# A change to a kernel

A Trainium2 kernel in Tile for eight cores. Each change is traced through the code before it is run; then its result is given, and at the end why.

## The inputs

From the reference program:

~~~python
D_MODEL = 1024
BATCH = 1
SEQ = 512
DEPTH = 1
HEAD_DIM = 64
HEADS_PER_GROUP = 4
ATTN_PAIRS = ((128, 1), (512, 4), (2048, 16))
N_GROUPS = 3
N_ATTN_HEADS = N_GROUPS * HEADS_PER_GROUP
ATTN_WIDTH = N_ATTN_HEADS * HEAD_DIM
ATTN_OUT_WIDTH = HEADS_PER_GROUP * HEAD_DIM
ATTN_BLOCK = 128
ALIBI_MAX_EXP = 8.0
CONF_WIDTH = 768
CONF_KERNEL = 31
SC_WIDTH = 768
SC_KERNEL = 3
N_BRANCHES = 3
D_FF = 2816
FFN_KERNEL = 3
NORM_EPS = 1e-6
IN_WIDTHS = (ATTN_WIDTH, ATTN_WIDTH, ATTN_WIDTH, CONF_WIDTH, CONF_WIDTH, SC_WIDTH, SC_WIDTH, SC_WIDTH, N_BRANCHES * D_MODEL)
IN_WIDTH = 3 * ATTN_WIDTH + 2 * CONF_WIDTH + 3 * SC_WIDTH + N_BRANCHES * D_MODEL
kernel_name = 'hybrid_dilated_attn_conformer_shortconv_block'
_first_inputs = setup_float32
_narrow_inputs = setup_float32
~~~

The reference program's inputs, by name, type and shape, before any split over the cores:

~~~text
x: bfloat16 [1, 512, 1024]
norm1_g: bfloat16 [1, 1024]
w_in: bfloat16 [1, 1024, 9216]
conf_dw_w: bfloat16 [1, 31, 768]
conf_dw_b: bfloat16 [1, 768]
conf_ln_g: bfloat16 [1, 768]
conf_ln_b: bfloat16 [1, 768]
w_conf_out: bfloat16 [1, 768, 1024]
sc_dw_w: bfloat16 [1, 3, 768]
w_sc_out: bfloat16 [1, 768, 1024]
w_attn_out: bfloat16 [1, 256, 1024]
w_o: bfloat16 [1, 1024, 1024]
norm2_g: bfloat16 [1, 1024]
w_up: bfloat16 [1, 1024, 5632]
ffn_dw_w: bfloat16 [1, 3, 5632]
w_down: bfloat16 [1, 2816, 1024]
final_g: bfloat16 [1024]
~~~

## The kernel

This version passes the check below.

~~~python
from concourse import mybir, bass
from concourse.libnrt import PhysicalAddress, get_dma_mask_from_physical, logical_to_physical_core_id
from concourse.kernels.custom_comms.mesh import tile_mesh_allgather_device, tile_mesh_alltoall_device
BF = mybir.dt.bfloat16
F32 = mybir.dt.float32
I32 = mybir.dt.int32
ALU = mybir.AluOpType
ACT = mybir.ActivationFunctionType
AX = mybir.AxisListType
G = [list(range(8))]
ALL8 = ("core_a", "core_b", "hbm")
BIG = -1.0e30
EPS = 1e-6
def input_shard_spec():
    return {
        "conf_dw_w": (None, None, ALL8),
        "conf_dw_b": (None, ALL8),
        "sc_dw_w": (None, None, ALL8),
    }
def kernel(tc, ins, outs):
    nc = tc.nc
    pid = nc.partition_id()
    hd = pid // 2
    par = pid % 2
    x, w_in = ins["x"], ins["w_in"]
    with (
        tc.tile_pool(name="wt", bufs=1) as wp,
        tc.tile_pool(name="cst", bufs=1) as cp,
        tc.tile_pool(name="act", bufs=1) as ap,
        tc.tile_pool(name="wk", bufs=2) as wk,
        tc.psum_pool(name="ps", bufs=1) as ps,
        tc.manual_schedule(engines={mybir.EngineType.PE, mybir.EngineType.DVE, mybir.EngineType.Activation}),
    ):
        def mmt(shape=(128, 512), dt=F32):
            return ps.tile(list(shape), dt, name="mm", tag="mm", bufs=4)
        def tpt(shape, dt=BF):
            return ps.tile(list(shape), dt, name="tp", tag="tp", bufs=2)
        def smt(shape, dt=F32):
            return ps.tile(list(shape), dt, name="sm", tag="sm", bufs=2)
        xv = x[0].rearrange("(j r) d -> r j d", r=16)
        xt = []
        sv = cp.tile([52, 96], BF, name="sv")
        nc.gpsimd.memset(sv[:], 0.0)
        g1r = cp.tile([8, 128], BF, name="g1r")
        for t in range(4):
            xx = ap.tile([128, 1024], BF, name="xt%d" % t)
            nc.sync.dma_start(out=xx[:], in_=xv[4 * t : 4 * t + 4])
            xt.append(xx)
            if t == 1:
                nc.sync.dma_start(out=g1r[:], in_=ins["norm1_g"][0].rearrange("(r c) -> r c", c=128))
        wq = wp.tile([128, 8, 9, 64], BF, name="wq", offset=0)
        wc = wp.tile([128, 8, 3, 128], BF, name="wc", offset=9216)
        wx = wp.tile([128, 8, 96], BF, name="wx", offset=15360)
        wg = wp.tile([128, 8, 384], BF, name="wg", offset=16896)
        def wcols(dst, col, n):
            nc.sync.dma_start(out=dst, in_=w_in[0, :, bass.ds(col, n)].rearrange("(k p) c -> p k c", p=128))
        def load_pair(i, col):
            wcols(wc[:, :, i, 0:96], pid * 96 + col, 96)
            wcols(wc[:, :, i, 96:128], pid * 96 + (3840 + 32 * i), 32)
        load_pair(0, 3072)
        load_pair(1, 2304)
        for o, i in (
            (sv[0:31], ins["conf_dw_w"][0]),
            (sv[32:35], ins["sc_dw_w"][0]),
            (sv[35:36], ins["conf_dw_b"][:, :]),
            (sv[36:44], ins["conf_ln_g"][0].rearrange("(r c) -> r c", c=96)),
            (sv[44:52], ins["conf_ln_b"][0].rearrange("(r c) -> r c", c=96)),
        ):
            nc.sync.dma_start(out=o, in_=i)
        wcols(wq[:, :, 3, :], hd * 64 + 256 * 3, 64)
        wcols(wq[:, :, 4, :], hd * 64 + 256 * 4, 64)
        for i in (0, 1, 2, 5, 6, 7, 8):
            wcols(wq[:, :, i, :], hd * 64 + 256 * i, 64)
        load_pair(2, 4608)
        wcols(wx[:], pid * 96 + 5376, 96)
        for kh in range(4):
            nc.sync.dma_start(
                out=wg[:, 2 * kh : 2 * kh + 2],
                in_=w_in[0, 256 * kh : 256 * kh + 256, bass.ds(pid * 384 + 6144, 384)].rearrange("(k p) n -> p k n", p=128),
            )
        FCH = [(0, 128), (128, 128), (256, 96)]
        wso = wp.tile([96, 8, 1024], BF, name="wso", offset=31232)
        sov = ins["w_sc_out"][0].rearrange("(r c) n -> c r n", c=96)
        for r in range(8):
            nc.sync.dma_start(out=wso[:, r], in_=sov[:, r])
        wao = wp.tile([64, 4, 1024], BF, name="wao", offset=23040)
        aov = ins["w_attn_out"][0].rearrange("(h d) n -> d h n", d=64)
        for r in range(0, 4, 2):
            nc.sync.dma_start(out=wao[:, r : r + 2], in_=aov[:, r : r + 2])
        wco = wp.tile([96, 8, 1024], BF, name="wco", offset=47616)
        cov = ins["w_conf_out"][0].rearrange("(r c) n -> c r n", c=96)
        for r in range(8):
            nc.sync.dma_start(out=wco[:, r], in_=cov[:, r])
        xo = ap.tile([64, 1024], BF, name="xo")
        nc.sync.dma_start(out=xo[:], in_=xv[bass.ds(pid * 2, 2)])
        woo = wp.tile([128, 8, 1024], BF, name="woo", offset=64000)
        oov = ins["w_o"][0].rearrange("(k p) n -> p k n", p=128)
        wu = wp.tile([128, 8, 2, 352], BF, name="wu", offset=80384)
        gfb = cp.tile([128, 512], BF, name="gfb")
        sw = cp.tile([34, 128], BF, name="sw")
        nc.gpsimd.memset(sw[:], 0.0)
        for hf in range(2):
            nc.sync.dma_start(out=gfb[hf * 64 : hf * 64 + 64, :], in_=ins["final_g"][hf * 512 : hf * 512 + 512].partition_broadcast(64))
        nc.sync.dma_start(out=sw[8:16], in_=ins["norm2_g"][0].rearrange("(r c) -> r c", c=128))
        fdw = ins["ffn_dw_w"][0]
        for hv in range(2):
            for ci, (c0, cn) in enumerate(FCH):
                r0 = 16 + (hv * 3 + ci) * 3
                nc.sync.dma_start(out=sw[r0 : r0 + 3, 0:cn], in_=fdw[:, bass.ds(pid * 352 + hv * 2816 + c0, cn)])
        wdv = ins["w_down"][0].rearrange("(r c) n -> c r n", c=352)
        wd = [wp.tile([cn, 8, 1024], BF, name="wd%d" % ci, offset=(31232, 47616, 0)[ci]) for ci, (c0, cn) in enumerate(FCH)]
        def load_wd(ci, rr, hf=None):
            c0, cn = FCH[ci]
            cs = slice(0, 1024) if hf is None else slice(512 * hf, 512 * hf + 512)
            nc.sync.dma_start(out=wd[ci][:, rr, cs], in_=wdv[c0 : c0 + cn, rr, cs])
        epst = cp.tile([128, 2], F32, name="epst")
        nc.vector.memset(epst[:, 0:1], EPS)
        nc.vector.memset(epst[:, 1:2], 4 * EPS)
        tabw = cp.tile([128, 1], F32, name="tabw")
        nc.scalar.activation(tabw[:], epst[:, 0:1], ACT.Sqrt)
        stb = cp.tile([128, 4, 3], F32, name="stb")
        for h in range(4):
            for g in range(3):
                nc.gpsimd.memset(stb[:, h, g : g + 1], -(2.0 ** (-8.0 * (4 * g + h + 1) / 12.0)))
        ptb = cp.tile([128, 2], F32, name="ptb")
        nc.gpsimd.memset(ptb[:, 0:1], 0.0)
        nc.gpsimd.memset(ptb[:, 1:2], 1.0)
        idb = cp.tile([128, 128], BF, name="idb")
        nc.gpsimd.memset(idb[:], 0.0)
        nc.gpsimd.affine_select(out=idb[:], in_=idb[:], compare_op=ALU.not_equal, fill=1.0, base=0, pattern=[[-1, 128]], channel_multiplier=1)
        tqi = cp.tile([128, 1], I32, name="tqi")
        for a in range(4):
            nc.gpsimd.iota(tqi[32 * a : 32 * a + 32, :], pattern=[[0, 1]], base=4 * a, channel_multiplier=16)
        nki = wk.tile([128, 512], I32, name="nki", tag="f2k", bufs=10)
        nc.gpsimd.iota(nki[:], pattern=[[-1, 16], [-16, 32]], base=0, channel_multiplier=0)
        nk1i = cp.tile([128, 128], I32, name="nk1i")
        nc.gpsimd.iota(nk1i[:], pattern=[[-4, 4], [-16, 32]], base=0, channel_multiplier=0)
        m2 = cp.tile([128, 128], F32, name="m2")
        nc.gpsimd.memset(m2[:], BIG)
        for a in range(4):
            nc.gpsimd.memset(m2[32 * a : 32 * a + 32, 32 * a : 32 * a + 32], 0.0)
        onesb = cp.tile([128, 128], BF, name="onesb")
        nc.vector.memset(onesb[:], 1.0)
        warm = cp.tile([128, 512], BF, name="warm")
        nc.vector.memset(warm[:], 0.0)
        X3 = [ap.tile([128, 544], BF, name="X3%d" % c) for c in range(3)]
        for c in range(3):
            nc.vector.memset(X3[c][:], 0.0)
        nsl = cp.tile([128, 3], F32, name="nsl")
        nc.vector.tensor_copy(out=nsl[:], in_=stb[:, bass.ds(hd, 1), :].rearrange("p a g -> p (a g)"))
        pv = cp.tile([128, 1], F32, name="pv")
        nc.vector.tensor_copy(out=pv[:], in_=ptb[:, bass.ds(par, 1)])
        tq = cp.tile([128, 1], F32, name="tq")
        bq = cp.tile([128, 2, 2], F32, name="bq")
        nk = wk.tile([128, 512], F32, name="nk", tag="f2k", bufs=10)
        eB = cp.tile([128, 32], BF, name="eB")
        id2 = cp.tile([64, 64], BF, name="id2")
        g1T = cp.tile([128, 8], F32, name="g1T")
        B0 = [cp.tile([128, 512], F32, name="B%d" % e) for e in range(2)]
        B12 = cp.tile([128, 256], F32, name="B12")
        bdm = {}
        def bias_sq(e):
            mk = wk.tile([128, 512], F32, name="bm%d" % e, tag="f2k", bufs=10)
            nc.scalar.activation(mk[:], nk[:], ACT.Square, bias=bq[:, e, 0:1])
            bdm[e] = mk
        def bias0(e):
            mk = bdm[e]
            d = wk.tile([128, 512], F32, name="bd%d" % e, tag="f2k", bufs=10)
            nc.scalar.activation(d[:], nk[:], ACT.Identity, scale=nsl[:, 0:1], bias=bq[:, e, 1:2])
            nc.gpsimd.tensor_scalar(out=mk[:], in0=mk[:], scalar1=4160.0, scalar2=BIG, op0=ALU.is_gt, op1=ALU.mult)
            nc.gpsimd.tensor_tensor(out=B0[e][:], in0=d[:], in1=mk[:], op=ALU.add)
        def bias12():
            d1 = cp.tile([128, 128], F32, name="d1")
            m1 = cp.tile([128, 128], F32, name="m1")
            nc.vector.tensor_copy(out=d1[:], in_=nk1i[:])
            nc.vector.tensor_scalar(out=d1[:], in0=d1[:], scalar1=tq[:], scalar2=None, op0=ALU.add)
            nc.vector.tensor_scalar(out=m1[:], in0=d1[:], scalar1=0.0, scalar2=BIG, op0=ALU.is_lt, op1=ALU.mult)
            nc.vector.tensor_tensor(out=m2[:], in0=m2[:], in1=m1[:], op=ALU.add)
            nc.vector.scalar_tensor_tensor(out=B12[:, 0:128], in0=d1[:], scalar=nsl[:, 1:2], in1=m1[:], op0=ALU.mult, op1=ALU.add)
            nc.vector.scalar_tensor_tensor(out=B12[:, 128:256], in0=d1[:], scalar=nsl[:, 2:3], in1=m2[:], op0=ALU.mult, op1=ALU.add)
        def keep_warm(n):
            o = smt([128, 512])
            for _ in range(n):
                nc.tensor.matmul(o[:], onesb[:], warm[:], start=True, stop=True)
        keep_warm(8)
        svT = cp.tile([96, 52], F32, name="svT")
        cB = cp.tile([128, 3, 8], BF, name="cB")
        dB = cp.tile([128, 3, 8, 32], BF, name="dB")
        hT = ap.tile([128, 8, 512], BF, name="hT", tag="big8")
        hTp = ap.tile([128, 8, 2, 4, 32], BF, name="hTp")
        hv6 = hT[:].rearrange("p k (a e q j) -> p k a e q j", a=4, e=2, q=2)
        g1b = g1T[:].unsqueeze(2).to_broadcast([128, 8, 128])
        tps = []
        pg = mmt()
        pa = mmt()
        def norm_evac(t):
            tp, tq2 = tps[t]
            ts = slice(t * 128, t * 128 + 128)
            nc.vector.tensor_tensor(out=hT[:, 0 : 8 - len(tq2), ts], in0=tp[:], in1=g1b[:, 0 : 8 - len(tq2)], op=ALU.mult)
            for i, q in enumerate(tq2):
                k = 5 + i
                nc.scalar.activation(hT[:, k, ts], q, ACT.Copy, scale=g1T[:, k : k + 1])
            for e in range(2):
                nc.gpsimd.tensor_copy(
                    out=hTp[:, :, e, t, :],
                    in_=hv6[:, :, t, e, bass.ds(par, 1), :].rearrange("p k q j -> p k (q j)"),
                )
        def cproj(t, only=None):
            ts = slice(t * 128, t * 128 + 128)
            for o, i in ((pg, 0), (pa, 1)):
                if only is None or only == i:
                    for k in range(8):
                        nc.tensor.matmul(o[:, ts], wc[:, k, i, :], hT[:, k, ts], start=(k == 0), stop=(k == 7))
        def norm_scale(t):
            sq = wk.tile([128, 1024], BF, name="sq", tag="f2k", bufs=10)
            ss = wk.tile([128, 1], F32, name="ss", bufs=4)
            nc.scalar.activation(sq[:], xt[t][:], ACT.Square, accum_out=ss[:])
            rs = wk.tile([128, 1], F32, name="rs", bufs=4)
            nc.scalar.activation(rs[:], ss[:], ACT.Sqrt, scale=1.0 / 1024, bias=epst[:, 0:1])
            nc.vector.reciprocal(rs[:], rs[:])
            xs = wk.tile([128, 1024], BF, name="xs", bufs=3)
            nc.vector.tensor_scalar(out=xs[:], in0=xt[t][:], scalar1=rs[:], scalar2=None, op0=ALU.mult)
            return xs
        def norm_transpose(xs):
            if len(tps) < 2:
                tp = tpt([128, 8, 128])
                tq2 = []
            else:
                tp = tpt([128, 5, 128])
                tB = mmt([128, 3, 128], BF)
                tq2 = [tB[:, i] for i in range(3)]
            tps.append((tp, tq2))
            for k in range(8):
                nc.tensor.transpose(tp[:, k, :] if k < 8 - len(tq2) else tq2[k - 5], xs[:, k * 128 : (k + 1) * 128], idb[:])
        xs0 = norm_scale(0)
        tp = smt([128, 8], BF)
        nc.tensor.transpose(tp[:], g1r[:], idb[0:8, 0:8])
        nc.vector.tensor_copy(out=g1T[:], in_=tp[:])
        norm_transpose(xs0)
        keep_warm(2)
        xs1 = norm_scale(1)
        norm_evac(0)
        norm_transpose(xs1)
        keep_warm(2)
        xs2 = norm_scale(2)
        norm_evac(1)
        cproj(0, 0)
        norm_transpose(xs2)
        cproj(0, 1)
        cproj(1, 0)
        norm_transpose(norm_scale(3))
        nc.scalar.activation(tabw[:], epst[:, 0:1], ACT.Tanh)
        cproj(1, 1)
        norm_evac(2)
        sp = tpt([128, 128])
        nc.tensor.transpose(sp[0:96, 0:52], sv[:], idb[0:52, 0:52])
        norm_evac(3)
        nc.vector.tensor_copy(out=tq[:], in_=tqi[:])
        tqp = cp.tile([128, 1], F32, name="tqp")
        nc.vector.tensor_tensor(out=tqp[:], in0=tq[:], in1=pv[:], op=ALU.add)
        for e in range(2):
            nc.vector.tensor_scalar(out=bq[:, e, 0:1], in0=tqp[:], scalar1=2.0 * e - 64.0, scalar2=None, op0=ALU.add)
            nc.vector.tensor_scalar(out=bq[:, e, 1:2], in0=tqp[:], scalar1=2.0 * e, scalar2=nsl[:, 0:1], op0=ALU.add, op1=ALU.mult)
        nc.vector.tensor_copy(out=nk[:], in_=nki[:])
        bias_sq(0)
        bias0(0)
        eA = cp.tile([128, 64], BF, name="eA")
        nc.vector.tensor_tensor(out=eA[:], in0=idb[:, 0:64], in1=idb[:, 64:128], op=ALU.add)
        nc.vector.tensor_tensor(out=eB[:], in0=eA[:, 0:32], in1=eA[:, 32:64], op=ALU.add)
        nc.vector.tensor_copy(out=svT[:], in_=sp[0:96, 0:52])
        bias12()
        cproj(2)
        cBp = smt([128, 3, 8])
        for c in range(3):
            for s in range(4):
                nc.tensor.matmul(
                    cBp[32 * s : 32 * s + 32, c, :], sv[0:52, 32 * c : 32 * c + 32], idb[0:52, s : s + 29 : 4], start=True, stop=True
                )
        cproj(3)
        nc.vector.tensor_scalar(out=cB[:], in0=cBp[:], scalar1=0.5, scalar2=None, op0=ALU.mult)
        hTp3 = hTp[:].rearrange("p k e a j -> p k (e a j)")
        def proj(o, w):
            for k in range(8):
                nc.tensor.matmul(o[:], w[:, k], hT[:, k, :], start=(k == 0), stop=(k == 7))
        sB = ap.tile([96, 512], F32, name="sB")
        th = wk.tile([96, 512], F32, name="th", tag="f2k", bufs=10)
        nc.scalar.activation(th[:], pg[0:96], ACT.Tanh, scale=0.5)
        nc.scalar.copy(sB[0:32], pg[96:128])
        for c in range(3):
            cs = slice(32 * c, 32 * c + 32)
            nc.vector.scalar_tensor_tensor(
                out=X3[c][0:32, 30:542].rearrange("p (j r) -> p r j", r=16),
                in0=th[cs].rearrange("p (r j) -> p r j", r=16), scalar=1.0,
                in1=pa[cs].rearrange("p (r j) -> p r j", r=16), op0=ALU.add, op1=ALU.mult,
            )
        for c in range(3):
            for s, cpy in ((1, nc.vector.tensor_copy), (2, nc.vector.tensor_copy), (3, nc.gpsimd.tensor_copy if c == 0 else nc.vector.tensor_copy)):
                cpy(out=X3[c][32 * s : 32 * s + 32, 0:540], in_=X3[c][0:32, s : s + 540])
        nc.vector.tensor_tensor(
            out=dB[:].rearrange("p c m o -> p (c m) o"),
            in0=eB[:].unsqueeze(1).to_broadcast([128, 24, 32]),
            in1=cB[:].rearrange("p c m -> p (c m)").unsqueeze(2).to_broadcast([128, 24, 32]), op=ALU.mult,
        )
        nc.vector.tensor_scalar(out=id2[:], in0=idb[0:64, 0:64], scalar1=2.0, scalar2=None, op0=ALU.mult)
        pk0 = mmt([128, 512])
        pk1 = mmt([128, 512])
        for k in range(8):
            nc.tensor.matmul(pk0[0:64, :], wq[:, k, 3, :], hT[:, k, :], start=(k == 0), stop=(k == 7))
            nc.tensor.matmul(pk1[64:128, 0:256], wq[:, k, 4, :], hTp3[:, k, :], start=(k == 0), stop=(k == 7))
        k0 = ap.tile([64, 512], BF, name="k0")
        nc.scalar.copy(k0[:], pk0[0:64, :])
        k1 = ap.tile([64, 256], BF, name="k1")
        nc.scalar.copy(k1[:], pk1[64:128, 0:256])
        pq = mmt([128, 256])
        for k in range(8):
            nc.tensor.matmul(pq[:], wq[:, k, 0:2, :], hTp3[:, k, :], start=(k == 0), stop=(k == 7))
        q0 = ap.tile([64, 256], BF, name="q0")
        nc.scalar.copy(q0[:], pq[0:64, :])
        q1 = ap.tile([64, 256], BF, name="q1")
        nc.scalar.copy(q1[:], pq[64:128, :])
        nc.scalar.copy(sB[32:64], pa[96:128])
        pq2 = mmt([128, 256])
        for k in range(8):
            nc.tensor.matmul(pq2[0:64, :], wq[:, k, 2, :], hTp3[:, k, :], start=(k == 0), stop=(k == 7))
            nc.tensor.matmul(pq2[64:128, :], wq[:, k, 5, :], hTp3[:, k, :], start=(k == 0), stop=(k == 7))
        q2 = ap.tile([64, 256], BF, name="q2")
        nc.scalar.copy(q2[:], pq2[0:64, :])
        k2 = ap.tile([64, 256], BF, name="k2")
        nc.scalar.copy(k2[:], pq2[64:128, :])
        bias_sq(1)
        bias0(1)
        pairm = cp.tile([128, 128], F32, name="pairm")
        idf = cp.tile([128, 128], F32, name="idf")
        nc.gpsimd.tensor_copy(out=idf[:], in_=idb[:])
        nc.gpsimd.tensor_tensor(out=pairm[:, 0:64], in0=idf[:, 0:64], in1=idf[:, 64:128], op=ALU.add)
        nc.gpsimd.tensor_copy(out=pairm[:, 64:128], in_=pairm[:, 0:64])
        pns = []
        def scores(e):
            es = slice(e * 128, e * 128 + 128)
            sA = smt([128, 512])
            nc.tensor.matmul(sA[:], q0[:, es], k0[:], start=True, stop=True)
            sB = smt([128, 256])
            nc.tensor.matmul(sB[:, 0:128], q1[:, es], k1[:, es], start=True, stop=True)
            nc.tensor.matmul(sB[:, 128:256], q2[:, es], k2[:, es], start=True, stop=True)
            sb = wk.tile([128, 768], F32, name="sb")
            nc.vector.scalar_tensor_tensor(out=sb[:, 0:512], in0=sA[:], scalar=0.125, in1=B0[e][:], op0=ALU.mult, op1=ALU.add)
            nc.vector.scalar_tensor_tensor(out=sb[:, 512:768], in0=sB[:], scalar=0.125, in1=B12[:], op0=ALU.mult, op1=ALU.add)
            nm = wk.tile([128, 1], F32, name="nm")
            nc.vector.reduce_max(nm[:], sb[:], axis=AX.X, negate=True)
            return sb, nm
        def expo(sb, nm):
            pr = wk.tile([128, 768], BF, name="pr")
            ls = wk.tile([128, 1], F32, name="ls")
            nc.scalar.activation(pr[:], sb[:], ACT.Exp, bias=nm[:], accum_out=ls[:])
            return pr, ls
        def softnorm(pr, ls):
            rl = wk.tile([128, 1], F32, name="rl")
            nc.vector.reciprocal(rl[:], ls[:])
            pn = wk.tile([128, 768], BF, name="pn")
            nc.vector.tensor_scalar(out=pn[:], in0=pr[:], scalar1=rl[:], scalar2=None, op0=ALU.mult)
            return pn
        oT = ap.tile([64, 8, 32], BF, name="oT")
        oTv = oT[:].rearrange("d (a e) j -> d a e j", e=2)
        def pvmul(e, pn):
            tp = tpt([128, 6, 128])
            for c in range(6):
                nc.tensor.transpose(tp[:, c, :], pn[:, c * 128 : c * 128 + 128], idb[:])
            pT = wk.tile([128, 6, 128], BF, name="pT")
            nc.vector.tensor_copy(out=pT[:], in_=tp[:])
            return pT
        def pvout(e, pT):
            po = smt([64, 128])
            for c in range(6):
                vv = v0[:, c, :] if c < 4 else v12[:, e, (c - 4) * 64 : (c - 4) * 64 + 64]
                nc.tensor.matmul(po[:], vv, pT[:, c, :], start=(c == 0), stop=(c == 5))
            nc.scalar.copy(oTv[:, :, e, :], po[:].rearrange("d (a j) -> d a j", a=4))
        pv0 = mmt([128, 4, 64])
        for c in range(4):
            for k in range(8):
                nc.tensor.matmul(pv0[:, c, :], hT[:, k, c * 128 : c * 128 + 128], wq[:, k, 6, :], start=(k == 0), stop=(k == 7))
        v0 = ap.tile([128, 4, 64], BF, name="v0")
        nc.scalar.copy(v0[:], pv0[:])
        sp0 = scores(0)
        cps = mmt([96, 512])
        for m in range(8):
            for c in range(3):
                nc.tensor.matmul(
                    cps[32 * c : 32 * c + 32, :], dB[:, c, m, :], X3[c][:, 4 * m : 4 * m + 512], start=(m == 0), stop=(m == 7)
                )
        ysb = ap.tile([96, 8, 64], BF, name="ysb")
        nc.scalar.activation(
            ysb[:].rearrange("p s t -> p (s t)").rearrange("p (r j) -> p r j", r=16),
            cps[:].rearrange("p (j r) -> p r j", r=16), ACT.Identity, bias=svT[:, 35:36],
        )
        yR = ap.tile([96, 8, 64], BF, name="yR")
        tile_mesh_alltoall_device(tc, yR[:], ysb[:], replica_groups=G)
        pv1 = mmt([128, 2, 128])
        for e in range(2):
            for k in range(8):
                nc.tensor.matmul(pv1[:, e, :], hTp3[:, k, e * 128 : e * 128 + 128], wq[:, k, 7:9, :], start=(k == 0), stop=(k == 7))
        v12 = ap.tile([128, 2, 128], BF, name="v12")
        nc.scalar.copy(v12[:], pv1[:])
        sp0 = expo(*sp0)
        sp1 = scores(1)
        pn0 = softnorm(*sp0)
        sp1 = expo(*sp1)
        pc = mmt()
        proj(pc, wc[:, :, 2, :])
        csb = wk.tile([96, 512], F32, name="csb", tag="f2k", bufs=10)
        nc.scalar.copy(csb[:], pc[0:96])
        nc.scalar.copy(sB[64:96], pc[96:128])
        nc.scalar.activation(tabw[:], epst[:, 0:1], ACT.Sqrt)
        px = mmt([96, 512])
        proj(px, wx)
        pn1 = softnorm(*sp1)
        sin_ = ap.tile([96, 2 + 512], BF, name="sin_")
        nc.vector.memset(sin_[:, 0:2], 0.0)
        nc.vector.tensor_tensor(
            out=sin_[:, 2:514].rearrange("p (j r) -> p r j", r=16),
            in0=csb[:].rearrange("p (r j) -> p r j", r=16),
            in1=px[:].rearrange("p (r j) -> p r j", r=16), op=ALU.mult,
        )
        pT0 = pvmul(0, pn0)
        s1 = wk.tile([96, 512], F32, name="s1", tag="f2k", bufs=10)
        s2 = wk.tile([96, 512], F32, name="s2", tag="f2k", bufs=10)
        nc.vector.tensor_scalar(out=s1[:], in0=sin_[:, 2:514], scalar1=svT[:, 34:35], scalar2=None, op0=ALU.mult)
        pT1 = pvmul(1, pn1)
        nc.vector.scalar_tensor_tensor(out=s2[:], in0=sin_[:, 1:513], scalar=svT[:, 33:34], in1=s1[:], op0=ALU.mult, op1=ALU.add)
        pm = smt([96, 64])
        for r in range(8):
            nc.tensor.matmul(pm[:], onesb[0:96, 0:96], yR[:, r, :], start=(r == 0), stop=(r == 7))
        yc = wk.tile([96, 8, 64], F32, name="yc", tag="f2k", bufs=10)
        nc.vector.scalar_tensor_tensor(
            out=yc[:], in0=pm[:].unsqueeze(1).to_broadcast([96, 8, 64]), scalar=-1.0 / 768, in1=yR[:], op0=ALU.mult, op1=ALU.add
        )
        ysq = ap.tile([96, 8, 64], BF, name="ysq")
        nc.scalar.activation(ysq[:], yc[:], ACT.Square)
        nc.vector.scalar_tensor_tensor(out=s1[:], in0=sin_[:, 0:512], scalar=svT[:, 32:33], in1=s2[:], op0=ALU.mult, op1=ALU.add)
        ssb = ap.tile([96, 8, 64], BF, name="ssb")
        nc.vector.tensor_tensor(
            out=ssb[:].rearrange("p s t -> p (s t)").rearrange("p (r j) -> p r j", r=16),
            in0=s1[:].rearrange("p (j r) -> p r j", r=16),
            in1=sB[:].rearrange("p (r j) -> p r j", r=16), op=ALU.mult,
        )
        oR = ap.tile([64, 8, 32], BF, name="oR")
        sR = ap.tile([96, 8, 64], BF, name="sR")
        gR = ap.tile([128, 8, 3, 64], BF, name="gR")
        for r in range(8):
            for hf in range(2):
                nc.sync.dma_start(out=woo[:, r, 512 * hf : 512 * hf + 512], in_=oov[:, r, 512 * hf : 512 * hf + 512])
        for kh in range(4):
            for hv in range(2):
                nc.sync.dma_start(
                    out=wu[:, 2 * kh : 2 * kh + 2, hv, :],
                    in_=ins["w_up"][0, 256 * kh : 256 * kh + 256, bass.ds(pid * 352 + hv * 2816, 352)].rearrange("(k p) n -> p k n", p=128),
                )
        for rr in range(4):
            load_wd(2, rr)
        gsb = ap.tile([128, 3, 512], BF, name="gsb")
        def gate(i):
            o = mmt()
            for k in range(8):
                nc.tensor.matmul(o[:], wg[:, k, i * 128 : i * 128 + 128], hT[:, k, :], start=(k == 0), stop=(k == 7))
            return o
        def gate_act(i, o):
            nc.scalar.activation(gsb[:, i, :], o[:], ACT.Tanh, scale=0.5)
        og = gate(0)
        pvout(0, pT0)
        pvout(1, pT1)
        pvr = smt([96, 64])
        for r in range(8):
            nc.tensor.matmul(pvr[:], onesb[0:96, 0:96], ysq[:, r, :], start=(r == 0), stop=(r == 7))
        rv = ap.tile([96, 64], F32, name="rv")
        nc.scalar.activation(rv[:], pvr[:], ACT.Sqrt, scale=1.0 / 768, bias=epst[0:96, 0:1])
        nc.scalar.activation(tabw[:], epst[:, 0:1], ACT.Tanh)
        gate_act(0, og)
        gate_act(1, gate(1))
        nc.vector.reciprocal(rv[:], rv[:])
        nc.vector.tensor_tensor(out=yc[:], in0=yc[:], in1=rv[:].unsqueeze(1).to_broadcast([96, 8, 64]), op=ALU.mult)
        nc.vector.tensor_tensor(out=yc[:], in0=yc[:], in1=svT[:, 36:44].unsqueeze(2).to_broadcast([96, 8, 64]), op=ALU.mult)
        nc.vector.tensor_tensor(out=yc[:], in0=yc[:], in1=svT[:, 44:52].unsqueeze(2).to_broadcast([96, 8, 64]), op=ALU.add)
        yt = wk.tile([96, 8, 64], F32, name="yt", tag="f2k", bufs=10)
        nc.scalar.activation(yt[:], yc[:], ACT.Tanh, scale=0.5)
        ya = ap.tile([96, 8, 64], BF, name="ya")
        nc.vector.scalar_tensor_tensor(out=ya[:], in0=yt[:], scalar=1.0, in1=yc[:], op0=ALU.add, op1=ALU.mult)
        gate_act(2, gate(2))
        with tc.collective(replica_groups=G, shared_outs=[oR[:], sR[:], gR[:]], sems=3) as cc:
            incs = [
                cc.remote_dma_broadcast_einops(oR[:], oT[:], remote_sem=cc.sems[0], rearrange="R p S f -> S p R f"),
                cc.remote_dma_broadcast_einops(sR[:], ssb[:], remote_sem=cc.sems[1], rearrange="R p S f -> S p R f"),
                cc.remote_dma_broadcast_einops(
                    gR[:], gsb[:].rearrange("p i (s t) -> p i s t", s=8), remote_sem=cc.sems[2], rearrange="R p i S t -> S p R i t"
                ),
            ]
            for i, t in enumerate((oR, sR, gR)):
                cc.wait_inc(cc.sems[i], incs[i], acquire=[t[:]])
        gRv = gR[:].rearrange("p r i t -> p (r i t)").rearrange("p (b f) -> p b f", b=3)
        nc.scalar.activation(tabw[:], epst[:, 0:1], ACT.Sqrt)
        swT = cp.tile([128, 34], F32, name="swT")
        tp = tpt([128, 64])
        nc.tensor.transpose(tp[:, 0:34], sw[:], idb[0:34, 0:34])
        nc.vector.tensor_copy(out=swT[:], in_=tp[:, 0:34])
        bS = mmt([128, 8, 64])
        for d in range(8):
            for r in range(8):
                nc.tensor.matmul(bS[:, d, :], wso[:, r, d * 128 : d * 128 + 128], sR[:, r, :], start=(r == 0), stop=(r == 7))
        bA = mmt([128, 8, 64])
        for d in range(8):
            for h in range(4):
                nc.tensor.matmul(
                    bA[:, d, :], wao[:, h, d * 128 : d * 128 + 128],
                    oR[:, 2 * h : 2 * h + 2, :].rearrange("d r j -> d (r j)"), start=(h == 0), stop=(h == 3),
                )
        bC = [mmt([128, 4, 64]), smt([128, 4, 64])]
        for d in range(8):
            for r in range(8):
                nc.tensor.matmul(bC[d // 4][:, d % 4, :], wco[:, r, d * 128 : d * 128 + 128], ya[:, r, :], start=(r == 0), stop=(r == 7))
        f = lambda t: t[:].rearrange("p d t -> p (d t)")
        u0 = wk.tile([128, 512], F32, name="u0", tag="f2k", bufs=10)
        u1 = wk.tile([128, 512], F32, name="u1", tag="f2k", bufs=10)
        u2 = wk.tile([128, 512], F32, name="u2", tag="f2k", bufs=10)
        mx = ap.tile([128, 8, 64], BF, name="mx")
        X2 = [mmt([128, 4, 64]), tpt([128, 4, 64], F32)]
        for d in range(8):
            nc.tensor.matmul(X2[d // 4][:, d % 4, :], xo[:, d * 128 : d * 128 + 128], id2[:], start=(d % 4 == 0), stop=False)
        hs = [slice(0, 256), slice(256, 512)]
        def gmul(u, g, b, h):
            nc.vector.scalar_tensor_tensor(out=u[:, hs[h]], in0=gRv[:, g, hs[h]], scalar=1.0, in1=b, op0=ALU.add, op1=ALU.mult)
        def uadd(h):
            nc.vector.tensor_tensor(out=u0[:, hs[h]], in0=u0[:, hs[h]], in1=u2[:, hs[h]], op=ALU.add)
        def umix(h):
            nc.vector.scalar_tensor_tensor(out=f(mx)[:, hs[h]], in0=u1[:, hs[h]], scalar=0.5, in1=u0[:, hs[h]], op0=ALU.mult, op1=ALU.add)
        gmul(u2, 2, f(bS)[:, hs[0]], 0)
        gmul(u0, 0, f(bA)[:, hs[0]], 0)
        gmul(u2, 2, f(bS)[:, hs[1]], 1)
        uadd(0)
        gmul(u1, 1, f(bC[0]), 0)
        gmul(u0, 0, f(bA)[:, hs[1]], 1)
        umix(0)
        uadd(1)
        gmul(u1, 1, f(bC[1]), 1)
        umix(1)
        def wu_scale(ka, kb):
            for k in range(ka, kb):
                nc.vector.tensor_scalar(
                    out=wu[:, k].rearrange("p a b -> p (a b)"), in0=wu[:, k].rearrange("p a b -> p (a b)"),
                    scalar1=swT[:, 8 + k : 9 + k], scalar2=None, op0=ALU.mult,
                )
        wu_scale(0, 4)
        for d in range(8):
            for k in range(4):
                nc.tensor.matmul(X2[d // 4][:, d % 4, :], woo[:, k, d * 128 : d * 128 + 128], mx[:, k, :], start=False, stop=False)
        xsq = ap.tile([128, 8, 64], BF, name="xsq")
        for d in range(8):
            for k in range(4, 8):
                nc.tensor.matmul(X2[d // 4][:, d % 4, :], woo[:, k, d * 128 : d * 128 + 128], mx[:, k, :], start=False, stop=(k == 7 and d % 4 == 3))
            if d % 4 == 3:
                nc.scalar.activation(
                    xsq[:, d - 3 : d + 1].rearrange("p d t -> p (d t)"), f(X2[d // 4]), ACT.Square
                )
        x2b = ap.tile([128, 8, 64], BF, name="x2b")
        pm2 = smt([128, 64])
        for d in range(8):
            nc.tensor.matmul(pm2[:], onesb[:], xsq[:, d, :], start=(d == 0), stop=(d == 7))
        r2 = ap.tile([128, 64], F32, name="r2")
        nc.scalar.activation(r2[:], pm2[:], ACT.Sqrt, scale=1.0 / 1024, bias=epst[:, 1:2])
        nc.vector.reciprocal(r2[:], r2[:])
        h2 = ap.tile([128, 8, 64], BF, name="h2")
        for hf in range(2):
            nc.vector.tensor_tensor(
                out=h2[:, 4 * hf : 4 * hf + 4], in0=X2[hf][:], in1=r2[:].unsqueeze(1).to_broadcast([128, 4, 64]), op=ALU.mult
            )
            nc.scalar.activation(x2b[:, 4 * hf : 4 * hf + 4], X2[hf][:], ACT.Copy, scale=0.5)
        nc.scalar.activation(tabw[:], epst[:, 0:1], ACT.Silu)
        hR = ap.tile([128, 4, 8, 2, 64], BF, name="hR", tag="big8")
        hRf = [hR[:, i].rearrange("p r d t -> p r (d t)") for i in range(4)]
        with tc.collective(replica_groups=G, shared_outs=hRf, sems=4) as cc:
            incs = [
                cc.remote_dma_broadcast_einops(
                    hRf[i], h2[:, 2 * i : 2 * i + 2].rearrange("p d t -> p (d t)"), remote_sem=cc.sems[i], repeat="R p f -> S p R f"
                )
                for i in range(4)
            ]
            for i in range(4):
                cc.wait_inc(cc.sems[i], incs[i], acquire=[hRf[i]])
        oAll = wp.tile([128, 2, 4, 512], BF, name="oAll", offset=64000)
        wu_scale(4, 8)
        for i in (0, 1):
            nc.gpsimd.tensor_copy(out=wd[i][0:1, :, 0:1024:512], in_=h2[0:1, :, 0:2])
        nc.gpsimd.tensor_copy(out=wd[2][0:1, 4:8, 0:1024:512], in_=h2[0:1, 4:8, 0:2])
        for ci, rs in ((0, range(8)), (1, range(8)), (2, range(4, 8))):
            for rr in rs:
                for hf in range(2):
                    load_wd(ci, rr, hf)
        nc.gpsimd.memset(oAll[:], 0.0)
        keep_warm(12)
        fR = []
        def ffn_mm(ci):
            c0, cn = FCH[ci]
            o = [mmt([cn, 512]), mmt([cn, 512])]
            order = [(hv, k) for k0 in (0, 2, 4, 6) for hv in range(2) for k in range(k0, k0 + 2)] if ci == 0 else [(hv, k) for hv in range(2) for k in range(8)]
            for hv, k in order:
                nc.tensor.matmul(o[hv][:], wu[:, k, hv, c0 : c0 + cn], hR[:, k // 2, :, k % 2, :], start=(k == 0), stop=(k == 7))
            return o
        ups = [[ap.tile([128, 514], BF, name="up%d%d" % (hv, i)) for i in range(2)] for hv in range(2)]
        for hv in range(2):
            for i in range(2):
                nc.vector.memset(ups[hv][i][:, 0:2], 0.0)
        def finish(ci, sl, zz):
            cn = FCH[ci][1]
            fs = ap.tile([cn, 8, 64], BF, name="fs%d" % ci)
            nc.vector.tensor_tensor(out=fs[:].rearrange("p s t -> p (s t)"), in0=sl[:], in1=zz[:], op=ALU.mult)
            fr = ap.tile([cn, 8, 64], BF, name="fr%d" % ci)
            tile_mesh_alltoall_device(tc, fr[:], fs[:], replica_groups=G)
            fR.append(fr)
        pend = None
        for ci, (c0, cn) in enumerate(FCH):
            o2 = ffn_mm(ci)
            z = []
            for hv in range(2):
                o = o2[hv]
                up = ups[hv][ci % 2][0:cn]
                cw = 16 + (hv * 3 + ci) * 3
                t0 = wk.tile([cn, 512], F32, name="t0%d" % hv, tag="f2k", bufs=10)
                t1 = wk.tile([cn, 512], F32, name="t1%d" % hv, tag="f2k", bufs=10)
                zz = wk.tile([cn, 512], F32 if hv == 0 else BF, name="zz%d" % hv, tag="f2k", bufs=10)
                nc.scalar.copy(
                    up[:, 2:514].rearrange("p (j r) -> p r j", r=16), o[:].rearrange("p (r j) -> p r j", r=16)
                )
                if ci == 2 and hv == 1:
                    nc.vector.tensor_scalar(out=t0[:], in0=up[:, 2:514], scalar1=swT[0:cn, cw + 2 : cw + 3], scalar2=None, op0=ALU.mult)
                else:
                    nc.scalar.activation(
                        t0[:].rearrange("p (j r) -> p r j", r=16), o[:].rearrange("p (r j) -> p r j", r=16),
                        ACT.Copy, scale=swT[0:cn, cw + 2 : cw + 3],
                    )
                if hv == 1:
                    sl = wk.tile([cn, 512], BF, name="sl", tag="f2k", bufs=10)
                    nc.scalar.activation(sl[:], z[0][:], ACT.Silu)
                nc.vector.scalar_tensor_tensor(out=t1[:], in0=up[:, 1:513], scalar=swT[0:cn, cw + 1 : cw + 2], in1=t0[:], op0=ALU.mult, op1=ALU.add)
                if hv == 0 and pend:
                    finish(*pend)
                nc.vector.scalar_tensor_tensor(
                    out=zz[:].rearrange("p (r j) -> p j r", r=16), in0=up[:, 0:512].rearrange("p (j r) -> p j r", r=16),
                    scalar=swT[0:cn, cw : cw + 1], in1=t1[:].rearrange("p (j r) -> p j r", r=16), op0=ALU.mult, op1=ALU.add,
                )
                z.append(zz)
            pend = (ci, sl, z[1])
        finish(*pend)
        nc.scalar.activation(tabw[:], epst[:, 0:1], ACT.Sqrt)
        F = mmt([128, 512])
        for hf in range(2):
            for d in range(4):
                nc.tensor.matmul(
                    F[hf * 64 : hf * 64 + 64, d * 128 : d * 128 + 128], x2b[:, hf * 4 + d, :], idb[:], start=(d == 0), stop=False
                )
        for ci, (c0, cn) in enumerate(FCH):
            for r in range(8):
                for hf in range(2):
                    nc.tensor.matmul(
                        F[hf * 64 : hf * 64 + 64, :], fR[ci][:, r, :], wd[ci][:, r, hf * 512 : hf * 512 + 512],
                        start=False, stop=(ci == 2 and r == 7),
                    )
        fsq = ap.tile([128, 512], BF, name="fsq")
        fss = ap.tile([128, 1], F32, name="fss")
        nc.scalar.activation(fsq[:], F[:], ACT.Square, accum_out=fss[:])
        Fg = wk.tile([128, 512], F32, name="Fg", tag="f2k", bufs=10)
        nc.vector.tensor_tensor(out=Fg[:], in0=F[:], in1=gfb[:], op=ALU.mult)
        pf = smt([128, 1])
        nc.tensor.matmul(pf[:], pairm[:], fss[:], start=True, stop=True)
        rf = ap.tile([128, 1], F32, name="rf")
        nc.scalar.activation(rf[:], pf[:], ACT.Sqrt, scale=1.0 / 1024, bias=epst[:, 0:1])
        nc.vector.reciprocal(rf[:], rf[:])
        fo = ap.tile([128, 512], BF, name="fo")
        nc.vector.tensor_scalar(out=fo[:], in0=Fg[:], scalar1=rf[:], scalar2=None, op0=ALU.mult)
        with tc.collective(replica_groups=G, shared_outs=[oAll[:, 0], oAll[:, 1]], sems=2) as cc:
            for arm in tc.SwitchCoreId([mybir.EngineType.Pool], n=128):
                rank = arm.logical % 8
                phys = [logical_to_physical_core_id(arm.logical - rank + r, arm.node_id_4) for r in range(8)]
                masks = [get_dma_mask_from_physical(p, phys[0]) for p in phys]
                root = PhysicalAddress.from_phys(phys[0], node_id=arm.node_id_4)
                cc.remote_dma(
                    oAll[:, rank // 4, rank % 4, :], fo[:], remote_sem=cc.sems[rank // 4],
                    pid=root.pnc, routing_id=root.rid, dma_engine_mask=masks[rank],
                )
                if rank == 0:
                    for g in range(2):
                        cc.wait_inc(cc.sems[g], sum(m.bit_count() for m in masks[4 * g : 4 * g + 4]), acquire=[oAll[:, g]])
        ov = outs[0][0].rearrange("(j r q) (f n) -> f q j r n", r=8, q=2, f=2)
        for g in range(2):
            for hf in range(2):
                for q in range(2):
                    p0 = hf * 64 + q * 32
                    (nc.sync if q else nc.scalar).dma_start(out=ov[hf, q, :, 4 * g : 4 * g + 4], in_=oAll[p0 : p0 + 32, g])
~~~

## The check

Each version is built for the chip and then run in the instruction-level simulator with its race detector on. The run must end, and the outputs must be finite and agree with the reference within bounds. A version can fail by a data race, a semaphore race, a deadlock, NaN or inf, wrong values, a read of memory that it has not written, or a refusal by the build. The simulator fills memory that was never written with NaN and refuses most reads of bytes that still belong to an earlier tile. Tile gives a tile its slot at its first write; tiles of one tag take their slots in the order in which the code first writes them, while other ready work may be reordered; a deadlock over slots is found when the kernel is built.

## Change 1, to the kernel above

~~~diff
--- before.py
+++ after.py
@@ -87,26 +87,28 @@
         aov = ins["w_attn_out"][0].rearrange("(h d) n -> d h n", d=64)
         for r in range(0, 4, 2):
             nc.sync.dma_start(out=wao[:, r : r + 2], in_=aov[:, r : r + 2])
+        gfb = cp.tile([128, 512], BF, name="gfb")
+        sw = cp.tile([34, 128], BF, name="sw")
+        nc.gpsimd.memset(sw[:], 0.0)
+        fdw = ins["ffn_dw_w"][0]
+        late = [(gfb[hf * 64 : hf * 64 + 64, :], ins["final_g"][hf * 512 : hf * 512 + 512].partition_broadcast(64)) for hf in range(2)]
+        late.append((sw[8:16], ins["norm2_g"][0].rearrange("(r c) -> r c", c=128)))
+        for hv in range(2):
+            for ci, (c0, cn) in enumerate(FCH):
+                r0 = 16 + (hv * 3 + ci) * 3
+                late.append((sw[r0 : r0 + 3, 0:cn], fdw[:, bass.ds(pid * 352 + hv * 2816 + c0, cn)]))
         wco = wp.tile([96, 8, 1024], BF, name="wco", offset=47616)
         cov = ins["w_conf_out"][0].rearrange("(r c) n -> c r n", c=96)
         for r in range(8):
             nc.sync.dma_start(out=wco[:, r], in_=cov[:, r])
+            o, i = late[r]
+            nc.sync.dma_start(out=o, in_=i)
+        nc.sync.dma_start(out=late[8][0], in_=late[8][1])
         xo = ap.tile([64, 1024], BF, name="xo")
         nc.sync.dma_start(out=xo[:], in_=xv[bass.ds(pid * 2, 2)])
         woo = wp.tile([128, 8, 1024], BF, name="woo", offset=64000)
         oov = ins["w_o"][0].rearrange("(k p) n -> p k n", p=128)
         wu = wp.tile([128, 8, 2, 352], BF, name="wu", offset=80384)
-        gfb = cp.tile([128, 512], BF, name="gfb")
-        sw = cp.tile([34, 128], BF, name="sw")
-        nc.gpsimd.memset(sw[:], 0.0)
-        for hf in range(2):
-            nc.sync.dma_start(out=gfb[hf * 64 : hf * 64 + 64, :], in_=ins["final_g"][hf * 512 : hf * 512 + 512].partition_broadcast(64))
-        nc.sync.dma_start(out=sw[8:16], in_=ins["norm2_g"][0].rearrange("(r c) -> r c", c=128))
-        fdw = ins["ffn_dw_w"][0]
-        for hv in range(2):
-            for ci, (c0, cn) in enumerate(FCH):
-                r0 = 16 + (hv * 3 + ci) * 3
-                nc.sync.dma_start(out=sw[r0 : r0 + 3, 0:cn], in_=fdw[:, bass.ds(pid * 352 + hv * 2816 + c0, cn)])
         wdv = ins["w_down"][0].rearrange("(r c) n -> c r n", c=352)
         wd = [wp.tile([cn, 8, 1024], BF, name="wd%d" % ci, offset=(31232, 47616, 0)[ci]) for ci, (c0, cn) in enumerate(FCH)]
         def load_wd(ci, rr, hf=None):
@@ -551,50 +553,48 @@
             for k in range(4):
                 nc.tensor.matmul(X2[d // 4][:, d % 4, :], woo[:, k, d * 128 : d * 128 + 128], mx[:, k, :], start=False, stop=False)
         xsq = ap.tile([128, 8, 64], BF, name="xsq")
+        x2b = ap.tile([128, 8, 64], BF, name="x2b")
         for d in range(8):
             for k in range(4, 8):
                 nc.tensor.matmul(X2[d // 4][:, d % 4, :], woo[:, k, d * 128 : d * 128 + 128], mx[:, k, :], start=False, stop=(k == 7 and d % 4 == 3))
             if d % 4 == 3:
                 nc.scalar.activation(
-                    xsq[:, d - 3 : d + 1].rearrange("p d t -> p (d t)"), f(X2[d // 4]), ACT.Square
-                )
-        x2b = ap.tile([128, 8, 64], BF, name="x2b")
+                    x2b[:, d - 3 : d + 1].rearrange("p d t -> p (d t)"), f(X2[d // 4]), ACT.Copy, scale=0.5
+                )
+        nc.scalar.activation(xsq[:, 0:4].rearrange("p d t -> p (d t)"), f(X2[0]), ACT.Square)
+        nc.scalar.activation(xsq[:, 4:8].rearrange("p d t -> p (d t)"), f(X2[1]), ACT.Square)
+        wu_scale(4, 8)
+        keep_warm(2)
         pm2 = smt([128, 64])
         for d in range(8):
             nc.tensor.matmul(pm2[:], onesb[:], xsq[:, d, :], start=(d == 0), stop=(d == 7))
         r2 = ap.tile([128, 64], F32, name="r2")
-        nc.scalar.activation(r2[:], pm2[:], ACT.Sqrt, scale=1.0 / 1024, bias=epst[:, 1:2])
+        nc.scalar.activation(r2[:], pm2[:], ACT.Sqrt, scale=1.0 / 4096, bias=epst[:, 0:1])
+        nc.scalar.activation(tabw[:], epst[:, 0:1], ACT.Silu)
         nc.vector.reciprocal(r2[:], r2[:])
-        h2 = ap.tile([128, 8, 64], BF, name="h2")
-        for hf in range(2):
-            nc.vector.tensor_tensor(
-                out=h2[:, 4 * hf : 4 * hf + 4], in0=X2[hf][:], in1=r2[:].unsqueeze(1).to_broadcast([128, 4, 64]), op=ALU.mult
-            )
-            nc.scalar.activation(x2b[:, 4 * hf : 4 * hf + 4], X2[hf][:], ACT.Copy, scale=0.5)
-        nc.scalar.activation(tabw[:], epst[:, 0:1], ACT.Silu)
         hR = ap.tile([128, 4, 8, 2, 64], BF, name="hR", tag="big8")
         hRf = [hR[:, i].rearrange("p r d t -> p r (d t)") for i in range(4)]
-        with tc.collective(replica_groups=G, shared_outs=hRf, sems=4) as cc:
+        rR = wp.tile([128, 8, 64], F32, name="rR", offset=72192)
+        with tc.collective(replica_groups=G, shared_outs=hRf + [rR[:]], sems=5) as cc:
             incs = [
                 cc.remote_dma_broadcast_einops(
-                    hRf[i], h2[:, 2 * i : 2 * i + 2].rearrange("p d t -> p (d t)"), remote_sem=cc.sems[i], repeat="R p f -> S p R f"
+                    hRf[i], x2b[:, 2 * i : 2 * i + 2].rearrange("p d t -> p (d t)"), remote_sem=cc.sems[i], repeat="R p f -> S p R f"
                 )
                 for i in range(4)
             ]
-            for i in range(4):
-                cc.wait_inc(cc.sems[i], incs[i], acquire=[hRf[i]])
+            incs.append(cc.remote_dma_broadcast_einops(rR[:], r2[:], remote_sem=cc.sems[4], repeat="R p f -> S p R f"))
+            for i, t in enumerate(hRf + [rR[:]]):
+                cc.wait_inc(cc.sems[i], incs[i], acquire=[t])
+        rRf = rR[:].rearrange("p r t -> p (r t)")
         oAll = wp.tile([128, 2, 4, 512], BF, name="oAll", offset=64000)
-        wu_scale(4, 8)
         for i in (0, 1):
-            nc.gpsimd.tensor_copy(out=wd[i][0:1, :, 0:1024:512], in_=h2[0:1, :, 0:2])
-        nc.gpsimd.tensor_copy(out=wd[2][0:1, 4:8, 0:1024:512], in_=h2[0:1, 4:8, 0:2])
+            nc.gpsimd.tensor_copy(out=wd[i][0:1, :, 0:1024:512], in_=x2b[0:1, :, 0:2])
+        nc.gpsimd.tensor_copy(out=wd[2][0:1, 4:8, 0:1024:512], in_=x2b[0:1, 4:8, 0:2])
         for ci, rs in ((0, range(8)), (1, range(8)), (2, range(4, 8))):
             for rr in rs:
                 for hf in range(2):
                     load_wd(ci, rr, hf)
-        nc.gpsimd.memset(oAll[:], 0.0)
-        keep_warm(12)
-        fR = []
+        keep_warm(4)
         def ffn_mm(ci):
             c0, cn = FCH[ci]
             o = [mmt([cn, 512]), mmt([cn, 512])]
@@ -606,47 +606,61 @@
         for hv in range(2):
             for i in range(2):
                 nc.vector.memset(ups[hv][i][:, 0:2], 0.0)
+        fsl = []
         def finish(ci, sl, zz):
             cn = FCH[ci][1]
             fs = ap.tile([cn, 8, 64], BF, name="fs%d" % ci)
             nc.vector.tensor_tensor(out=fs[:].rearrange("p s t -> p (s t)"), in0=sl[:], in1=zz[:], op=ALU.mult)
-            fr = ap.tile([cn, 8, 64], BF, name="fr%d" % ci)
-            tile_mesh_alltoall_device(tc, fr[:], fs[:], replica_groups=G)
-            fR.append(fr)
+            fsl.append(fs)
         pend = None
         for ci, (c0, cn) in enumerate(FCH):
             o2 = ffn_mm(ci)
-            z = []
-            for hv in range(2):
-                o = o2[hv]
-                up = ups[hv][ci % 2][0:cn]
-                cw = 16 + (hv * 3 + ci) * 3
-                t0 = wk.tile([cn, 512], F32, name="t0%d" % hv, tag="f2k", bufs=10)
-                t1 = wk.tile([cn, 512], F32, name="t1%d" % hv, tag="f2k", bufs=10)
-                zz = wk.tile([cn, 512], F32 if hv == 0 else BF, name="zz%d" % hv, tag="f2k", bufs=10)
-                nc.scalar.copy(
-                    up[:, 2:514].rearrange("p (j r) -> p r j", r=16), o[:].rearrange("p (r j) -> p r j", r=16)
-                )
-                if ci == 2 and hv == 1:
-                    nc.vector.tensor_scalar(out=t0[:], in0=up[:, 2:514], scalar1=swT[0:cn, cw + 2 : cw + 3], scalar2=None, op0=ALU.mult)
-                else:
-                    nc.scalar.activation(
-                        t0[:].rearrange("p (j r) -> p r j", r=16), o[:].rearrange("p (r j) -> p r j", r=16),
-                        ACT.Copy, scale=swT[0:cn, cw + 2 : cw + 3],
-                    )
-                if hv == 1:
-                    sl = wk.tile([cn, 512], BF, name="sl", tag="f2k", bufs=10)
-                    nc.scalar.activation(sl[:], z[0][:], ACT.Silu)
-                nc.vector.scalar_tensor_tensor(out=t1[:], in0=up[:, 1:513], scalar=swT[0:cn, cw + 1 : cw + 2], in1=t0[:], op0=ALU.mult, op1=ALU.add)
-                if hv == 0 and pend:
-                    finish(*pend)
+            up = [ups[hv][ci % 2][0:cn] for hv in range(2)]
+            cw = [16 + (hv * 3 + ci) * 3 for hv in range(2)]
+            t0 = [wk.tile([cn, 512], F32, name="t0%d" % hv, tag="f2k", bufs=10) for hv in range(2)]
+            t1 = [wk.tile([cn, 512], F32, name="t1%d" % hv, tag="f2k", bufs=10) for hv in range(2)]
+            zz = [wk.tile([cn, 512], BF if hv else F32, name="zz%d" % hv, tag="f2k", bufs=10) for hv in range(2)]
+            def evac(hv, eng):
+                src = o2[hv]
+                if eng is nc.gpsimd:
+                    src = wk.tile([cn, 512], F32, name="raw", tag="f2k", bufs=10)
+                    nc.scalar.copy(src[:], o2[hv][:])
+                eng.tensor_tensor(
+                    out=up[hv][:, 2:514].rearrange("p (j r) -> p r j", r=16), in0=src[:].rearrange("p (r j) -> p r j", r=16),
+                    in1=rRf[0:cn].rearrange("p (r j) -> p r j", r=16), op=ALU.mult,
+                )
+            def tap2(hv):
+                nc.scalar.activation(t0[hv][:], up[hv][:, 2:514], ACT.Copy, scale=swT[0:cn, cw[hv] + 2 : cw[hv] + 3])
+            def tap1(hv):
                 nc.vector.scalar_tensor_tensor(
-                    out=zz[:].rearrange("p (r j) -> p j r", r=16), in0=up[:, 0:512].rearrange("p (j r) -> p j r", r=16),
-                    scalar=swT[0:cn, cw : cw + 1], in1=t1[:].rearrange("p (j r) -> p j r", r=16), op0=ALU.mult, op1=ALU.add,
-                )
-                z.append(zz)
-            pend = (ci, sl, z[1])
+                    out=t1[hv][:], in0=up[hv][:, 1:513], scalar=swT[0:cn, cw[hv] + 1 : cw[hv] + 2], in1=t0[hv][:], op0=ALU.mult, op1=ALU.add
+                )
+            def tap0(hv):
+                nc.vector.scalar_tensor_tensor(
+                    out=zz[hv][:].rearrange("p (r j) -> p j r", r=16), in0=up[hv][:, 0:512].rearrange("p (j r) -> p j r", r=16),
+                    scalar=swT[0:cn, cw[hv] : cw[hv] + 1], in1=t1[hv][:].rearrange("p (j r) -> p j r", r=16), op0=ALU.mult, op1=ALU.add,
+                )
+            evac(0, nc.vector if ci == 2 else nc.gpsimd)
+            tap2(0)
+            if pend:
+                finish(*pend)
+            tap1(0)
+            evac(1, nc.vector)
+            tap2(1)
+            tap0(0)
+            sl = wk.tile([cn, 512], BF, name="sl", tag="f2k", bufs=10)
+            nc.scalar.activation(sl[:], zz[0][:], ACT.Silu)
+            tap1(1)
+            tap0(1)
+            pend = (ci, sl, zz[1])
         finish(*pend)
+        fR = [ap.tile([cn, 8, 64], BF, name="fr%d" % ci) for ci, (c0, cn) in enumerate(FCH)]
+        with tc.collective(replica_groups=G, shared_outs=[t[:] for t in fR], sems=3) as cc:
+            incs = [
+                cc.remote_dma_broadcast_einops(fR[i][:], fsl[i][:], remote_sem=cc.sems[i], rearrange="R p S f -> S p R f") for i in range(3)
+            ]
+            for i in range(3):
+                cc.wait_inc(cc.sems[i], incs[i], acquire=[fR[i][:]])
         nc.scalar.activation(tabw[:], epst[:, 0:1], ACT.Sqrt)
         F = mmt([128, 512])
         for hf in range(2):
~~~

### Trace

1. Hunks in diff order.
 - `gfb`, `sw` and its memset move ahead of `wco`; their DMAs become a list `late`, interleaved with the `wco` loads.
 - `x2b` moves up and is written by ACT from `X2`. The two Squares follow, `wu_scale(4, 8)` moves ahead, and `keep_warm(2)` is added (tag `sm`).
 - `r2` changes scale and bias, and `h2` disappears.
 - The gather sends `x2b` into `hR` and `r2` into a new `rR` at offset 72192, with 5 semaphores.
 - The gating copies read `x2b`; `nc.gpsimd.memset(oAll[:], 0.0)` is deleted; `keep_warm(12)` becomes 4.
 - The FFN loop is rewritten with `evac`, `tap2`, `tap1`, `tap0` and a new `raw` tile in tag `f2k`. The three all-to-alls become one collective with 3 semaphores.

2. Does `late` hold enough entries, and are its names bound? Two for `gfb`, one for `norm2_g` and six for `fdw` make 9. The loop uses `late[0]` to `late[7]`, then `late[8]`. `FCH` is set before `wso`, above this point. The last entry is hv=1, ci=2: r0 = 16+15 = 31, rows 31 to 33 of 34. The memset of `sw` precedes the DMAs in program order, so Tile tracks that write-after-write. This closes.

3. Is the normalisation still right? `id2` has 2.0 on the diagonal and `mx` carries the matching factor 2, so `X2` = 2x. The old `r2` was 1/sqrt(4ms+4eps), multiplied by 2x. The new one is 1/sqrt(sum(4x²)/4096+eps) = 1/sqrt(ms+eps), and `x2b` = 0.5·X2 = x. The product x·r2 is the same. `norm2_g` is folded into `wu` by `wu_scale`, and both ranges 0–4 and 4–8 run before `ffn_mm`. `r2` depends only on the token, so multiplying after the up projection is valid, and it comes before the convolution taps. The values agree.

4. Do the columns of `rR` match those of `o`? The moving operand `hR[:, k // 2, :, k % 2, :]` has columns (r, t), 8×64. `rR` is [128, 8, 64] and is flattened as (r t). Both are then read as `(r j)` with r=16, so column c meets column c. All partitions of `r2` are equal because `onesb` sums over all 128, so `rRf[0:cn]` fits. It matches.

5. Are the operands legal? For ci=0 and 1, `evac(0, nc.gpsimd)` reads `raw`, an SBUF copy made by `nc.scalar.copy`, and `rRf`, also SBUF; GpSimd touches no PSUM. In the `nc.vector` form, one input is PSUM (`o2[hv]`) and the other is SBUF, within the limit of one PSUM tensor input that the Trainium skill gives on its PSUM page. `tap2` reads `up` in SBUF on ACT. All legal.

6. Could tag `f2k` jam? First writes in ci=0 are raw, t0_0, t1_0, t0_1, zz0, sl, t1_1, zz1: eight. ci=1 adds eight more, in positions 9 to 16. If the slots rotate, position 16 (zz1 of ci=1) takes the slot of position 6 (sl of ci=0), which `finish` reads after `tap2(0)` of ci=1, earlier in DVE order. In that rotation position 11 (t1_0) needs raw of ci=0, long read. ci=2 has no raw: its t0_0 is position 17 and would take the slot of position 7 (t1_1 of ci=0), already used by `tap0(1)`. No cycle appears.

7. PSUM tag `sm` has bufs=2. `keep_warm(2)` takes the slot after `bC[1]`, or the one before it; `pm2` and `keep_warm(4)` follow. `bC[1]` is read by `gmul(u1, 1, ...)` before these on DVE. This closes.

8. Is `rR` placed safely? It spans 72192 + 8·64·4 = 74240 bytes. `woo` spans 64000 to 80384, so `rR` lies over `woo`; `wu` starts at 80384. The last `woo` read is the k=4..7 matmul loop, which `x2b` and `r2` depend on locally. For peers, `rR[:]` is listed in `shared_outs`, as `hRf` is, and those receivers also reuse memory (tag `big8`, over `hT`). The printed lines do not show the readiness exchange inside `tc.collective`; nothing there separates `rR` from `hRf`.

9. The collective for `fR` uses 3 semaphores, one per tile, with `incs[i]` awaited on `cc.sems[i]` and `acquire=[fR[i][:]]`. Each `fsl[i]` is written by `finish`, and the last `finish(*pend)` precedes it. All three have length 3. This is the same shape as the `oR`/`sR` gather, and no wait is shared.

10. What was the deleted `memset(oAll)` for? `oAll` spans 64000 to 64000+2·4·512·2 = 72192, the lower half of `woo`. Its remaining writer is `cc.remote_dma(oAll[:, rank // 4, rank % 4, :], fo[:], ..., pid=root.pnc, routing_id=root.rid, ...)`, where `root` is built from `phys[0]`. On rank 0 the eight senders fill (0,0) to (1,3). On rank 3 the send targets index (0,3) on core 0, not on rank 3. So on ranks 1 to 7 no instruction writes the local `oAll`.

11. Do ranks 1 to 7 read it? The tail `dma_start(out=ov[hf, q, :, 4 * g : 4 * g + 4], in_=oAll[p0 : p0 + 32, g])` stands outside `tc.SwitchCoreId` and has no condition on rank. With g in 0..1, hf in 0..1 and q in 0..1, eight DMAs on every core read all of `oAll`. Only the wait is under `if rank == 0`. On rank 3 the first DMA, g=0, p0=0, reads partitions 0–31 at 64000 to 68096. These hold `woo[:, 0]` and `woo[:, 1]`, loaded by `oov` DMAs and never replaced by a write of `oAll`.

12. Does another write cover those bytes? `rR` begins at 72192, just past the end. `wd` offsets 31232, 47616 and 0 each end by 64000 (47616+16384 = 64000). No write of `oAll` remains on ranks 1 to 7; before the change, the memset supplied it. The simulator refuses most reads of bytes still belonging to an earlier tile, and those bytes belong to `woo`.

13. Weighing: the arithmetic, slots, operands and new collectives close on the printed lines. The deleted memset leaves a read on seven cores of `oAll` bytes that none of them ever writes, on every schedule. Less likely alternatives are that the collective's `shared_outs` counts as handing over the bytes, or that the stale weights reach a compared output as wrong values. The forecast is a refused read of another tile's data at the output stores.

Verdict before the run: it reads memory that it has not written, or goes out of bounds (chance of passing: 9 in 100).

### Result

The version read memory that it had not written, or went out of bounds.

~~~text
concourse.bass_interp.WorkerFailure: Worker process crashed during simulation: 2 (exit code 1), 3 (exit code 1), 5 (exit code 1), 6 (exit code 1)
Worker 2 raised RuntimeError: Attempt to read data for sbuf tensor oAll_1163 (id: 134) accessed memory that's potentially conflicting with
- woo_194 (line 109, id: 22)
(The other workers' errors are in this exception's `raised`, and on stderr.)
~~~

## Trying a fix

Steps 10 to 12 found this fault. Worker 2's message names oAll_1163 as the tensor being read and woo_194 as the conflicting one: the tail stores read oAll bytes that the deleted memset used to write. The repair restores that write on every core.

~~~diff
--- before.py
+++ after.py
@@ -595,4 +595,5 @@
                 for hf in range(2):
                     load_wd(ci, rr, hf)
+        nc.gpsimd.memset(oAll[:], 0.0)
         keep_warm(4)
         def ffn_mm(ci):
~~~

The memset writes all of oAll on every core, after the last reads of woo and before the final sends, as in the passing kernel. It ends at 72192, where rR begins, so it leaves the gathered factors alone. It adds one Pool instruction ahead of the evac calls and no semaphore or slot. A fault hidden behind the crash, in the rR gather or the merged fR collective, remains the main risk, and a modest one. Chance of passing: 88 in 100.

The patched version passed the check.

The pass confirms that the missing local write was the fault and that the rest of the change, `rR` and the merged `fR` collective included, satisfies the check with it; the patched version was not run on a chip. The patch cures the fault by giving `oAll` a writer on every core. It gives up one part of the change, the deletion of the memset on Pool. The stores on ranks 1 to 7 again send out zeros, as in the passing kernel.

## Why change 1 failed

The deciding rule comes from the stated check: most reads of bytes that still belong to an earlier tile are refused, and the message shows that these reads of `oAll` were. Before the change, the Pool memset of `oAll` took the bytes over from `woo` on every core, so the unconditional stores had a local writer even where no peer sent anything.

On a chip the stores would read old `woo` weights without an error. Rank 0's copy is overwritten in full either way, and the printed code does not show whether the other cores' outputs count, so harm is unclear (not run).

The trace in hindsight. Steps 10 to 12 decided it and hold: the root-only destination, the unconditional stores, and no other local write.

Step 6 holds on a recount: ci=1 has raw at 9, t0_0 at 10 and t1_0 at 11, and with ten buffers position 11 reuses the slot of position 1, which is raw of ci=0, if slots rotate as the step assumes.

Step 8 rested on the unprinted inside of `tc.collective`; the patched version keeps `rR` there, so the check accepts it. Its pass also bears out steps 6, 7 and 9 for the check.

To carry over. When a memset of a tile is deleted, whether or not the tile lies over an older one, check each core separately: a remote send that fills only the root's copy leaves unconditional reads on the other cores without a writer.
